# A change to a kernel

A Trainium2 kernel in raw Bass. Each change is traced through the code before it is run; then its result is given, and at the end why.

## The inputs

From the reference program:

~~~python
D_MODEL = 1024
BATCH = 1
SEQ = 512
DEPTH = 2
N_A = max(1, DEPTH // 2)
N_B = DEPTH - N_A
HGRN_HEADS = 8
HGRN_DK = D_MODEL // HGRN_HEADS
HGRN_DV = D_MODEL // HGRN_HEADS
HGRN_FDIM = HGRN_HEADS * HGRN_DK
HGRN_CHUNK = 16
SB_HEADS = 8
SB_HEAD_DIM = 128
SB_DIM = SB_HEADS * SB_HEAD_DIM
SB_QBLOCK = 128
PEER_HEADS = 4
PEER_NKEYS = 128
PEER_N = PEER_NKEYS * PEER_NKEYS
PEER_DK = 256
PEER_TOPK = 16
PEER_TOKEN_BLOCK = 128
NORM_EPS = 1e-6
DEPTH_2 = 1
CONV_CH = 512
CONV_WIDTH = 31
N_HEADS = 8
N_KV_HEADS = 2
HEAD_DIM = 64
WINDOW = 128
ATTN_BLOCK = 128
N_GROUPS = 4
EXPERTS_PER_GROUP = 8
N_EXPERTS = N_GROUPS * EXPERTS_PER_GROUP
EXPERT_TOP_K = 2
D_FF_EXPERT = 512
MOE_BLOCK = 128
Q_DIM = N_HEADS * HEAD_DIM
KV_DIM = N_KV_HEADS * HEAD_DIM
IN_COLS = 2 * CONV_CH + Q_DIM + 2 * KV_DIM + 2 * D_MODEL
_drawn_inputs = setup_inputs
def setup_inputs(seed=0):
    out = dict(first_inputs(seed))
    for name, value in second_inputs(seed + 1).items():
        if name != "x":
            out[name + "_2"] = value
    return out
def setup_inputs(seed=0):
    import zlib
    import numpy as np
    out = dict(_drawn_inputs(seed))
    spreads = {}
    factors = {'norm_mix_g': 3.157,
     'norm_ffn_g': 3.292,
     'hgrn_onorm_g': 2.845,
     'kv_ada_b': 3.149,
     'kv_norm_g': 3.787,
     'ln_conv_g_2': 2.969,
     'ln_conv_b_2': 3.198,
     'sinks_2': 3.951,
     'b_expert_2': 9.667,
     'b_group_2': 3.629}
    for name, (base, spread) in spreads.items():
        noise = np.random.default_rng([zlib.crc32(name.encode()), seed]).standard_normal(out[name].shape)
        drawn = base * np.exp(spread * noise) if base else spread * noise
        out[name] = __import__('jax').numpy.asarray(drawn.astype(out[name].dtype))
    for name, factor in factors.items():
        out[name] = (out[name] * factor).astype(out[name].dtype)
    return out
~~~

## The kernel

This version passes the check below. Parts that the changes do not touch are left out, as marked.

~~~python
import concourse.bass as bass
from concourse import mybir
from contextlib import ExitStack
F32 = mybir.dt.float32
I32 = mybir.dt.int32
U32 = mybir.dt.uint32
ALU = mybir.AluOpType
ACT = mybir.ActivationFunctionType
AXIS_X = mybir.AxisListType.X
P = 128
D = 1024
SEQ = 512
# ... lines 13 to 24 left out
def build_program(nc, A, out):
    ctx = ExitStack()
    with ctx:
        sems = {}
        def sem(name):
            if name not in sems:
                sems[name] = ctx.enter_context(nc.semaphore(name))
            return sems[name]
        REG = TT * D
        layout, at = {}, 0
        for name, words in (("h", REG), ("w0", REG), ("w1", REG), ("moda", 6 * D), ("r0", REG), ("r1", REG),
                            ("r2", REG), ("r3", REG), ("r4", REG), ("r5", REG), ("r6", REG), ("t", 3 * D),
                            ("ident", P), ("ones", P), ("negones", P), ("negtri", P), ("before", P),
                            ("chunk_causal", P), ("not_first", SEQ), ("c_rep", KD * P), ("cols", 128), ("iota", 64),
                            ("tiny", 384)):
            layout[name] = at
            at += words
        WORDS = at
        arena = ctx.enter_context(nc.sbuf_tensor("arena", [P, WORDS], F32))
        psum = ctx.enter_context(nc.psum_tensor("psum", [P, 8, 512], F32))
        def mem(name, off, *dims, parts=(0, P), dt=None):
            pat, step = [], 1
            for d in reversed(dims):
                if isinstance(d, tuple):
                    pat.append([d[0], d[1]])
                    step = d[0] * d[1]
                else:
                    pat.append([step, d])
                    step *= d
            ap = bass.AP(arena, parts[0] * WORDS + layout[name] + off, [[WORDS, parts[1]]] + pat[::-1])
            return ap if dt is None else ap.bitcast(dt)
        def bank(b, off=0, *dims, parts=(0, P)):
            pat, step = [], 1
            for d in reversed(dims or (512,)):
                if isinstance(d, tuple):
                    pat.append([d[0], d[1]])
                    step = d[0] * d[1]
                else:
                    pat.append([step, d])
# ... lines 64 to 105 left out
        def load_weights(sp):
            for i, src in enumerate(stream):
# ... lines 108 to 146 left out
        def enter(eng, n):
            if n:
                for e in ENG:
                    eng.wait_ge(sem(f"left_{e}"), n)
        def leave(eng, who):
            eng.drain().then_inc(sem(f"left_{who}"), 1)
        chained = {"dve": 0, "act": 0, "pool": 0}
        def linker(eng, who):
            def link(ins):
                chained[who] += 1
                ins.then_inc(sem(f"chain_{who}"), 1)
                eng.wait_ge(sem(f"chain_{who}"), chained[who])
# ... lines 159 to 170 left out
        STAGED = lambda at, n: mem("t", 0, P, parts=(at, n))
        ONC = lambda h: mem("tiny", 96 + h, 1)
        def setup_sp(sp):
            for at, n, row in ((48, 8, A["c"][0]), (64, 16, A["ada_b"][0, 0:2 * D]), (80, 8, A["norm_mix_g"][0]),
                               (56, 8, A["hgrn_lb_logits"][0]), (88, 8, A["hgrn_lb_logits"][1])):
                sp.dma_start(STAGED(at, n), row.rearrange("(k p) -> k p", p=P)).then_inc(sem("staged"), 16)
            for j in range(FIRST_CHUNKS):
                mod_load(sp, j)
        def setup_pool(pool):
# ... lines 180 to 196 left out
                               pattern=[[0, SEQ // CHUNK], [1, CHUNK]], channel_multiplier=0)
            pool.affine_select(out=mem("negtri", 0, P), in_=mem("negones", 0, P), compare_op=ALU.is_ge, fill=0.0,
                               base=0, pattern=[[-1, P]], channel_multiplier=1)
            pool.affine_select(out=mem("before", 0, P), in_=ones, compare_op=ALU.is_gt, fill=0.0,
                               base=0, pattern=[[1, P]], channel_multiplier=-1)
            cc = MASK(0, CPT, CHUNK)
            link(pool.affine_select(out=cc, in_=cc, compare_op=ALU.is_ge, fill=0.0, base=0,
                                    pattern=[[-CHUNK, CPT], [0, CHUNK]], channel_multiplier=1))
            link(pool.affine_select(out=cc, in_=cc, compare_op=ALU.is_ge, fill=0.0, base=0,
                                    pattern=[[CHUNK, CPT], [1, CHUNK]], channel_multiplier=-1))
            for q in range(GR):
                link(pool.tensor_copy(mem("cols", 72, 32, parts=(32 * q, 32)), mem("ident", 32 * q, 32, parts=(32 * q, 32))))
            link(pool.memset(NEGMASK, 0.0))
            link(pool.affine_select(out=NEGMASK, in_=NEGMASK, compare_op=ALU.is_gt, fill=NEG, base=0,
                                    pattern=[[1, P]], channel_multiplier=-1))
            for lv in range(1, LEVELS):
                w = CHUNK << (lv - 1)
                n = P // (2 * w)
                view = mem("not_first", lv * P + w, (2 * w, n), w, dt=I32)
                link(pool.memset(view, 1))
                link(pool.affine_select(out=view, in_=view, compare_op=ALU.is_ge, fill=0.0, base=0,
                                        pattern=[[-2 * w, n], [0, w]], channel_multiplier=1))
                link(pool.affine_select(out=view, in_=view, compare_op=ALU.is_ge, fill=0.0, base=w - 1,
                                        pattern=[[2 * w, n], [0, w]], channel_multiplier=-1))
            for q in range(4):
                pool.memset(mem("cols", 121, 1, parts=(32 * q, 1)), 1.0)
            pool.drain().then_inc(sem("consts"), 1)
        def setup_act(act):
            def x_half(half):
                act.dma_start(mem("h", 2 * D * half, 2, D), A["x"][0].rearrange("(t p) d -> p t d", p=P)[:, 2 * half:2 * half + 2])\
                    .then_inc(sem(f"x_in{half}"), 16)
            for at, n, row in ((0, 16, A["kv_ada_b"]), (16, 16, A["ada_b"][1, 0:2 * D]),
                               (32, 8, A["kv_norm_g"]), (40, 8, A["norm_mix_g"][1]), (96, 8, A["hgrn_onorm_g"][0])):
                act.dma_start(STAGED(at, n), row.rearrange("(k p) -> k p", p=P)).then_inc(sem("staged"), 16)
            x_half(0)
            act.dma_start(KEYS_RAW, KEYS0).then_inc(sem("keys_in"), 16)
            act.dma_start(mem("r1", 0, 2 * D, parts=(0, 1)), A["norm_ffn_g"].rearrange("(a l) n -> a (l n)", a=1))\
                .then_inc(sem("gains_in"), 16)
            x_half(1)
            act.wait_ge(sem("columns"), 1)
            act.activation(mem("tiny", 104, KD), mem("tiny", 48, KD), ACT.Silu).then_inc(sem("c_silu"), 1)
            act.wait_ge(sem("lb"), 1)
            act.activation(mem("cols", COL_LB, 8), mem("cols", COL_L0, 8), ACT.Sigmoid).then_inc(sem("lb"), 1)
            act.wait_ge(sem("consts"), 1)
        def setup_dve(dve):
            dve.wait_ge(sem("turned_columns"), 1)
            dve.tensor_copy(mem("tiny", 0, 104), bank(0, 0, 104)).then_inc(sem("columns"), 1)
            dve.wait_ge(sem("columns"), 1)
            dve.tensor_tensor(mem("cols", COL_L0, 8), mem("tiny", 56, 8), mem("tiny", 88, 8), ALU.subtract)\
               .then_inc(sem("lb"), 1)
            dve.wait_ge(sem("c_silu"), 1)
            dve.tensor_copy(mem("tiny", 128, KD, 32), mem("tiny", 104, (1, KD), (0, 32))).then_inc(sem("c_silu"), 1)
            dve.wait_ge(sem("lb"), 2)
            dve.tensor_scalar(mem("cols", COL_OMLB, 8), mem("cols", COL_LB, 8), -1.0, 1.0, ALU.mult, ALU.add)
            dve.wait_ge(sem("consts"), 1)
        def setup_pe(pe):
            pe.wait_ge(sem("ident"), 1)
            pe.wait_ge(sem("staged"), 160)
            pe.transpose(bank(0, 0, 104), STAGED(0, 104), mem("ident", 0, 104, parts=(0, 104))).then_inc(sem("turned_columns"), 1)
            pe.wait_ge(sem("c_silu"), 2)
            pe.wait_ge(sem("consts"), 1)
        def last_norm(scale, ready):
            def act_part(act):
                for t in range(TT):
                    ready(act, t)
                    act.activation(mem("t", 2 * D, D), H(t), ACT.Square,
                                   accum_out=mem("cols", COL_SS + t, 1)).then_inc(sem("norm_sq"), 1)
                    act.wait_ge(sem("norm_sq"), t + 1)
                    act.activation(mem("cols", COL_RMS + t, 1), mem("cols", COL_SS + t, 1), ACT.Sqrt, scale=1.0 / D,
                                   bias=col(COL_EPS)).then_inc(sem("norm_rms"), 1)
            def dve_part(dve):
                link = linker(dve, "dve")
                for t in range(TT):
                    dve.wait_ge(sem("norm_rms"), t + 1)
                    link(dve.reciprocal(mem("cols", COL_RSTD + t, 1), mem("cols", COL_RMS + t, 1)))
                    dve.scalar_tensor_tensor(H(t), H(t), mem("cols", COL_RSTD + t, 1), scale, ALU.mult, ALU.mult)\
                       .then_inc(sem("norm_xn"), 1)
            return dict(act=act_part, dve=dve_part)
        Q2 = 2 * PH
        NS = NSEL // GR
# ... lines 277 to 283 stand in the diff
        ORDERS = [order(16 if w in (1, 2) else 8) for w in range(TILES // 2)]
# ... lines 285 to 299 stand in the diff
        SC_REST = lambda g: mem("t", g * P, P)
        SPREAD = lambda q, *dims: mem("t", D + (q % 2) * 512, *dims)
        LANE = mem("cols", 72, 32)
        TURNED = lambda t, *dims: mem("tiny", 256 + (t % 2) * NSEL, *(dims or (NSEL,)))
        E1 = lambda t, o, *dims: mem("chunk_causal", (t % 2) * NSEL + o, *dims)
        ROWS_V = lambda t, c, n=1: mem("tiny", 128 + (t % 2) * NSEL + c, n, dt=U32)
        small = lambda off, *dims, dt=None: mem("moda", 2 * D + off, *dims, dt=dt)
        O_V, O_I, O_IF, O_BEST, O_FLAT, O_A, O_B, O_AF, O_BF, O_E1, O_E2 = 0, 128, 256, 384, 448, 512, 576, 640, 704, 768, 832
        O_SUM = 896
        par_small = lambda off, t, *dims, dt=None: mem("moda", 4 * D + (t % 2) * 256 + off, *dims, dt=dt)
        O_GATE, O_IDX, O_HID, O_W = 0, 64, 128, 192
        def route_dve(dve, t, link):
            l = t // TT
            V = lambda g, o, n=8: small(O_V + g * PK + o, n)
            I = lambda g, o: small(O_I + g * PK + o, 8, dt=U32)
            if l:
                dve.wait_ge(sem("b_act"), b_act(t >= TT + 2, "sc3"))
            else:
                dve.wait_ge(sem("a_act"), a_act(t >= 2, "sc3" if t else "sc1"))
            for g in range(Q2):
                last = dve.max(V(g, 0), SC(t % TT, g))
            link(last)
            yield
            for half in range(2):
                for g in range(4 * half, 4 * half + 4):
                    dve.max_index(I(g, 0), V(g, 0), SC(t % TT, g))
                    last = dve.match_replace(SC_REST(g), V(g, 0), SC(t % TT, g), -3e38)
                link(last)
                yield
            for g in range(Q2):
                last = dve.max(V(g, 8), SC_REST(g))
            link(last)
            yield
            for g in range(Q2):
                last = dve.max_index(I(g, 8), V(g, 8), SC_REST(g))
            link(last)
            yield
            C1 = lambda h: mem("t", h * 256, 256)
            link(dve.tensor_tensor(mem("t", 0, PH, PK, PK), small(O_V, (2 * PK, PH), (1, PK), (0, PK)),
                                   small(O_V + PK, (2 * PK, PH), (0, PK), (1, PK)), ALU.add))
            dve.tensor_copy(small(O_IF, Q2 * PK), small(O_I, Q2 * PK, dt=U32))
            B = lambda h, o: small(O_BEST + h * PK + o, 8)
            Fl = lambda h, o: small(O_FLAT + h * PK + o, 8, dt=U32)
            for h in range(PH):
                last = dve.max(B(h, 0), C1(h))
            link(last)
            yield
            for h in range(PH):
                dve.max_index(Fl(h, 0), B(h, 0), C1(h))
                last = dve.match_replace(C1(h), B(h, 0), C1(h), -3e38)
            link(last)
            yield
            for h in range(PH):
                last = dve.max(B(h, 8), C1(h))
            link(last)
            gate = par_small(O_GATE, t, PH, PK)
            dve.tensor_tensor(gate, small(O_BEST, PH, PK), small(O_BEST, (PK, PH), (0, PK)), ALU.subtract)\
               .then_inc(sem("best"), 1)
            for h in range(PH):
                last = dve.max_index(Fl(h, 8), B(h, 8), C1(h))
            link(last)
            yield
            dve.tensor_single_scalar(small(O_A, NSEL, dt=U32), small(O_FLAT, NSEL, dt=U32), 4, ALU.logical_shift_right)
            link(dve.tensor_single_scalar(small(O_B, NSEL, dt=U32), small(O_FLAT, NSEL, dt=U32), PK - 1, ALU.bitwise_and))
            dve.tensor_copy(small(O_AF, NSEL), small(O_A, NSEL, dt=U32))
            link(dve.tensor_copy(small(O_BF, NSEL), small(O_B, NSEL, dt=U32)))
            oh = (mem("t", 0, NSEL, PK), mem("t", 0, PH, PK, PK))
            for o_sel, o_out, which in ((O_AF, O_E1, 0), (O_BF, O_E2, 1)):
                link(dve.tensor_tensor(oh[0], small(o_sel, (1, NSEL), (0, PK)), mem("iota", 0, (0, NSEL), (1, PK)), ALU.is_equal))
                link(dve.tensor_tensor(oh[1], oh[1], small(O_IF + which * PK, (2 * PK, PH), (0, PK), (1, PK)), ALU.mult))
                link(dve.tensor_reduce(small(o_out, NSEL) if which else E1(t, 0, NSEL), oh[0], AXIS_X, ALU.add))
                if which == 0:
                    yield
            link(dve.scalar_tensor_tensor(E1(t, 0, NSEL), E1(t, 0, NSEL), float(NKEYS), small(O_E2, NSEL),
                                          ALU.mult, ALU.add))
            if l:
                link(dve.tensor_scalar(E1(t, 0, NSEL), E1(t, 0, NSEL), float(l * NKEYS * NKEYS), None, ALU.add))
            dve.tensor_copy(par_small(O_IDX, t, NSEL, dt=U32), E1(t, 0, NSEL)).then_inc(sem("experts"), 1)
            yield
        U_TAB, V_TAB = (A[n].rearrange("l n d -> (l n) d") for n in ("peer_u", "peer_v"))
        G2 = lambda t, n0=0, n=D: mod((MOD0, MOD1)[t // TT]["g2"], n0, n)
        ACC, XB0 = 4, 6
        TURN = lambda t: (ACC, XB0)[t % 2]
        def gather_pool(pool, v, t, s):
            if s == 0:
                pool.wait_ge(sem("rows_v" if v else "experts"), t + 1)
            if (v, t, s) == (0, 0, 0):
                pool.wait_ge(sem("a_pe"), a_pe(0, "sc3"))
            for p in range(GR // PAIR):
                n = PAIR_NO[v, t, s, p]
                ring_free(pool, n)
                for k in range(PAIR):
# ... lines 392 to 398 stand in the diff
            for p in range(GR // PAIR):
                n = PAIR_NO[0, t, s, p]
                ring_filled(dve, n)
                for k in range(PAIR):
                    row = RING(n, k)
                    last = dve.tensor_tensor_reduce(out=row, in0=row, in1=bank(XB0, 0, D), scale=1.0, scalar=0.0,
                                                    op0=ALU.mult, op1=ALU.add,
                                                    accum_out=par_small(O_HID + s * GR + p * PAIR + k, t, 1))
                last.then_inc(sem("u_used"), 1)
        U_ALL = lambda t: (t + 1) * NS * (GR // PAIR)
        V_ALL = lambda t: (t + 1) * NS
        def x_copy_dve(dve, t):
            if t:
                dve.wait_ge(sem("u_used"), U_ALL(t - 1))
            if t and t % 2 == 0:
                dve.wait_ge(sem("turned"), t)
            if t >= TT:
                dve.wait_ge(sem("b_dve"), b_dve(t >= TT + 2, f"xn{t % 2}"))
            else:
                dve.wait_ge(sem("a_dve"), a_dve(t >= 2, f"xn{t % 2}"))
            dve.tensor_copy(bank(XB0, 0, D), mem("r0", t % TT * D, D)).then_inc(sem("x_copied"), 1)
        def gelu_act(act, t):
            act.wait_ge(sem("u_used"), U_ALL(t))
            act.activation(par_small(O_W, t, NSEL), par_small(O_HID, t, NSEL), ACT.Gelu).then_inc(sem("gelu"), 1)
        def gate_exp_act(act, t):
            gate = par_small(O_GATE, t, NSEL)
            act.wait_ge(sem("best"), t + 1)
            act.activation(gate, gate, ACT.Exp).then_inc(sem("gate_exp"), 1)
        def weights_dve(dve, t, link):
            gate = par_small(O_GATE, t, PH, PK)
            dve.wait_ge(sem("gate_exp"), t + 1)
            link(dve.tensor_reduce(small(O_SUM, PH), gate, AXIS_X, ALU.add))
            link(dve.reciprocal(small(O_SUM, PH), small(O_SUM, PH)))
            link(dve.tensor_tensor(gate, gate, small(O_SUM, (1, PH), (0, PK)), ALU.mult))
            dve.wait_ge(sem("gelu"), t + 1)
            dve.tensor_tensor(par_small(O_W, t, NSEL), par_small(O_W, t, NSEL), par_small(O_GATE, t, NSEL), ALU.mult)\
               .then_inc(sem("weights"), 1)
        def turned_pe(pe, t, b, src):
            for g in range(GR):
                for k in range(GR):
                    last = pe.matmul(bank(b, g * NS, NS, parts=(32 * k, 32)), lhsT=mem("ident", 32 * g, 32),
                                     rhs=src(k), start=True, stop=True)
            return last
        def turn_rows_pe(pe, t):
            pe.wait_ge(sem("experts"), t + 1)
            if t >= 2:
                pe.wait_ge(sem("acc_used"), t - t % 2)
            turned_pe(pe, t, ACC + t % 2, lambda k: E1(t, k, (GR, NS))).then_inc(sem("turn_rows"), 1)
        def turn_rows_dve(dve, t):
            dve.wait_ge(sem("turn_rows"), t + 1)
            dve.tensor_copy(ROWS_V(t, 0, NSEL), bank(ACC + t % 2, 0, NSEL)).then_inc(sem("rows_v"), 1)
        def turn_pe(pe, t):
            pe.wait_ge(sem("weights"), t + 1)
            if t % 2 == 0:
                pe.wait_ge(sem("rows_v"), t + 1)
            if t % 2:
                pe.wait_ge(sem("u_used"), U_ALL(t))
            turned_pe(pe, t, TURN(t), lambda k: par_small(O_W + k, t, (GR, NS))).then_inc(sem("turn_mm"), 1)
        def turn_dve(dve, t):
            dve.wait_ge(sem("turn_mm"), t + 1)
            dve.tensor_copy(TURNED(t), bank(TURN(t), 0, NSEL)).then_inc(sem("turned"), 1)
        def spread_dve(dve, t, q):
            dve.wait_ge(sem("turned"), t + 1)
            g = 4 * t + q
            if g >= 2:
                dve.wait_ge(sem("v_used"), 4 * (g - 1))
            dve.tensor_tensor(SPREAD(q, GR, GR, 32), mem("tiny", 256 + (t % 2) * NSEL + 4 * q, (NS, GR), (1, GR), (0, 32)),
                              mem("cols", 72, (0, GR), (0, GR), (1, 32)), ALU.mult).then_inc(sem("spread"), 1)
        def sum_pe(pe, t, s):
            if s == 0 and t:
                pe.wait_ge(sem("acc_used"), t)
            if s % 4 == 0:
                pe.wait_ge(sem("spread"), t * 4 + s // 4 + 1)
            pairs = [PAIR_NO[1, t, s, p] for p in range(GR // PAIR)]
            for n in pairs:
                ring_filled(pe, n)
            for half in range(2):
                for g in range(GR):
                    last = pe.matmul(bank(ACC + half, 0, 512, parts=(32 * g, 32)),
                                     lhsT=mem("t", D + (s // 4 % 2) * 512 + (g * GR + s % 4) * 32, 32),
                                     rhs=RING(pairs[g // PAIR], g % PAIR)[:, half * 512:(half + 1) * 512],
# ... lines 480 to 493 left out
        SIX = ["sh1", "sc1", "g1", "sh2", "sc2", "g2"]
        ROW_NO = {j: ROW_NAMES.index(n) * 2 + h for j, (n, h) in enumerate(CHUNKS) if n in ROW_NAMES}
        rows_before = lambda j: sum(i < j for i in ROW_NO)
# ... lines 497 to 501 left out
        def mod_source(j):
# ... lines 503 to 505 left out
            l, at = (0, SIX.index(n[:-2])) if n[-2:] == "_0" else (1, SIX.index(n))
            return w_cols(ada[l], 1024 * at + 512 * h), A["ada_b"][l:l + 1, 1024 * at + 512 * h:1024 * at + 512 * h + 512]
        FIRST_CHUNKS = 4
        MOD_W = lambda j: mem(("r5", "r6", "r3", "r2")[j] if j < FIRST_CHUNKS else ("r5", "r6")[j % 2], 0, KD, 512)
        MOD_ACC = lambda j: mem("r0", 2 * D + 512 * (j % 2), 512)
        MOD_ROW = lambda j: mem(("r0", "r1")[j // 2 % 2], 3 * D + 512 * (j % 2), 512, parts=(0, 1))
        MOD_GAIN = lambda j: mem("r1", D * (CHUNKS[j][0] == "sc2") + 512 * CHUNKS[j][1], 512, parts=(0, 1))
# ... lines 513 to 515 left out
        def mod_load(eng, j):
            eng.dma_start(MOD_W(j), mod_source(j)[0]).then_inc(sem(f"mod_w{j % 2}" if j >= FIRST_CHUNKS else f"mod_first{j}"), 16)
        def mod_arrived(eng, j):
            if j >= FIRST_CHUNKS:
                eng.wait_ge(sem(f"mod_w{j % 2}"), 16 * ((j - FIRST_CHUNKS) // 2 + 1))
            else:
                eng.wait_ge(sem(f"mod_first{j}"), 16)
# ... lines 523 to 543 left out
        def mod_stored(eng, j):
            eng.wait_ge(sem(f"mod_stored{j % 4}"), 16 * sum(i <= j and i % 4 == j % 4 for i in ROW_NO))
        def mods_stored(eng):
            for j in sorted(ROW_NO)[-4:]:
                mod_stored(eng, j)
        def mod_acc_dve(dve, j, link):
            if j >= 2:
                dve.wait_ge(sem("mod_mm"), j - 1)
            if BY_PE[j]:
                dve.wait_ge(sem("mod_part"), sum(BY_PE[:j + 1]))
# ... lines 554 to 584 left out
        def mod_out_dve(dve, j, link):
# ... lines 586 to 590 left out
            if j in ROW_NO:
                dve.wait_ge(sem(f"mod_bias{j % 4}"), 16 * sum(i <= j and i % 4 == j % 4 for i in ROW_NO))
# ... lines 593 to 607 left out
        A_REGION = {("X", 0): ("r2", 0), ("F", 0): ("r2", 2 * D), ("C", 0): ("r3", 0), ("Q", 0): ("r3", 2 * D),
                    ("KN", 0): ("r4", 0), ("V", 0): ("r4", 2 * D), ("X", 1): ("r5", 0), ("F", 1): ("r5", 2 * D),
                    ("C", 1): ("r6", 0), ("Q", 1): ("r6", 2 * D), ("KN", 1): ("r0", 2 * D), ("V", 1): ("r1", 2 * D)}
# ... lines 611 to 635 left out
        A_PE = [["kt0", "kt1"] * (hf == 0) + four("turn") + four("f") + four("q") + four("v") + four("g") + [f"s{lv}{j}" for lv in range(LEVELS) for j in range(4)]
# ... lines 637 to 753 left out
        QUERY_W = mem("r4", 0, KD, 512)
# ... lines 755 to 757 left out
        SKTA = lambda g, n=P: mem("r1", 2 * D + g * P, n)
# ... lines 759 to 868 left out
        def first_act(act, hf):
# ... lines 870 to 881 left out
            for k in range(KD):
                if k % 2 == 0:
                    on_pe(f"turn{k // 2}")
# ... lines 885 to 947 left out
        def lead_act(act, on_pe, on_dve, on_self, did):
# ... lines 949 to 972 left out
            def scores(i):
                for a in range(2):
                    on_pe(f"sc{2 * i + a}")
                    did(act.activation(mem("r1", i * D + a * 512, 512), bank((2, 1)[a]), ACT.Copy))
# ... lines 977 to 1183 left out
        def tail_act(act, hf, on_pe, on_dve, on_self, did, junk, xa, qr):
# ... lines 1185 to 1205 left out
            for i in range(4):
                did(act.activation(mem("r1", (2 * hf + i // 2) * D + (i % 2) * 512, 512), bank(i), ACT.Copy))
# ... lines 1208 to 1231 left out
        VT = lambda n, h: mem("r6", n * D + h * P, P)
        QR = lambda hf, g, o=0, n=256: mem("r1", hf * 2 * D + g * 256 + o, n)
# ... lines 1234 to 1236 left out
        AW = lambda hf, h, o=0, n=256: mem("r1", hf * 2 * D + (h % 2) * D + o, n)
# ... lines 1238 to 1242 left out
        B_PE = (four("turn") + four("k") + four("v") + four("q") + by_head("av", "cs", "z") + four("o") + four("turn_2_")
# ... lines 1244 to 1250 left out
        def block_pe(pe, hf):
# ... lines 1252 to 1259 left out
            turned_both_pe(pe, lambda i, k: mem("r1", (2 * hf + i) * D + k * P, P), did)
# ... lines 1261 to 1307 left out
        def block_act(act, hf):
# ... lines 1309 to 1325 left out
            for i in range(2):
                t = 2 * hf + i
                on_self(f"rs_{i}")
                did(act.activation(mem("r1", t * D, D), H(t), ACT.Copy, scale=mem("cols", COL_RSTD + t, 1)))
            for k in range(KD):
                if k % 2 == 0:
                    on_pe(f"turn{k // 2}")
# ... lines 1333 to 1339 left out
            for i in range(4):
                on_pe(f"v{i}")
                did(act.activation(mem("r6", (2 * hf + i % 2) * D + (i // 2) * 512, 512), bank(i), ACT.Copy))
# ... lines 1343 to 1366 left out
            yield from tail_act(act, hf, on_pe, on_dve, on_self, did, lambda i: mem("r1", (2 * hf + i) * D, D),
# ... lines 1368 to 1395 left out
        CV = lambda c, o, n: mem("r6", c * PADW + o, n)
        K_2 = lambda t0, n, parts=(0, P): mem("r6", CC * PADW + t0, n, parts=parts)
        V_2 = lambda blk, c0=0, n=P: mem("r6", CC * PADW + 5 * P + blk * P + c0, n)
        C_SMALL = CC * PADW + 10 * P
        CCOL = lambda c, r, n=1: mem("r6", C_SMALL + c * CROWS + r, n)
        st2 = lambda off, h, n=2: mem("r6", C_SMALL + 136 + (h % 2) * 64 + off, n)
        SINKS = lambda h=0, n=1: mem("r6", C_SMALL + 264 + h, n)
        MIX2C = lambda k=0, n=1: mem("r6", C_SMALL + 272 + k, n)
# ... lines 1404 to 1406 left out
        X6 = lambda hf, k, o=0, n=256: mem("r1", hf * 2 * D + k * 256 + o, n)
        Y2 = lambda hf, c, n=256: mem("r0", hf * 2 * D + c * 256, n)
        QO = lambda hf, j, o=0, n=256, parts=(0, P): mem("r0", hf * 2 * D + D + j * 256 + o, n, parts=parts)
        S2 = lambda hf, h, o=0, *dims: mem("r1", (h % 2) * 512 + o, *(dims or (512,)))
        PT2 = lambda hf, h, o=0, n=512: mem("r1", D + (h % 2) * 512 + o, n)
# ... lines 1412 to 1423 left out
        beside = lambda order, at: [n for j in range(AH + 2) for n in
                                    [f"{name}{j - lag}" for lag, name in order[:at] if 0 <= j - lag < AH] + GATES2[j:j + 1]
                                    + [f"{name}{j - lag}" for lag, name in order[at:] if 0 <= j - lag < AH]]
        PE_HEADS = ((0, "z"), (1, "tr"), (2, "av"))
        ACT_HEADS = ((1, "pt"), (2, "oe"), (0, "ex"))
        C_PE = [(four("turn") + ["g0", "g1", "a0", "a1", "q0", "q1", "kk", "vv"] + heads
# ... lines 1430 to 1596 left out
        def second_act(act, hf):
# ... lines 1598 to 1601 left out
            def rms(i, name, junk="r1"):
# ... lines 1603 to 1613 left out
            if hf == 0:
                act.wait_ge(sem("conv_tr"), 1)
                act.activation(mem("r6", C_SMALL, CC * CROWS), bank(0, 0, CC * CROWS), ACT.Copy).then_inc(sem("conv_cols"), 1)
# ... lines 1617 to 1620 left out
            for k in range(KD):
                if k % 2 == 0:
                    on_pe(f"turn{k // 2}")
# ... lines 1624 to 1702 left out
        def second_dve(dve, hf, link):
# ... lines 1704 to 1708 left out
            def taps(seg):
                done = sum(n for s, n in TAP_SEGS[hf].items() if s < seg)
# ... lines 1711 to 1719 left out
            if hf == 0:
                dve.wait_ge(sem("c_const"), 16 * C_LOADS)
                dve.wait_ge(sem("window"), 1)
                dve.memset(mem("r6", 0, (PADW, CC), CW - 1), 0.0)
# ... lines 1724 to 1743 left out
            for b in range(2):
                on_pe(f"a{b}")
                on_act(f"g{b}")
                did(dve.tensor_tensor(mem("r6", 2 * b * PADW + CW - 1 + 256 * hf, (PADW, 2), 256), bank(2 + b, 0, 2, 256),
# ... lines 1748 to 1820 left out
        def second_loads(act):
# ... lines 1822 to 1826 left out
            for i, name in enumerate(("b_dw_2", "ln_conv_g_2", "ln_conv_b_2")):
# ... lines 1828 to 1845 left out
        def segs_at(w, s):
            if w in (1, 2):
                return sum(seg_step(i) == s for i in range(SEGS))
            if w == 0:
                return sum(first_step(i) == s for i in range(A_SEGS))
            return sum(seg2_step(i) == s for i in range(SEGS2))
# ... lines 1852 to 1858 left out
        def rows_pe(pe):
# ... lines 1860 to 1865 left out
            for s, _ in enumerate(first_pe(pe, 0)):
# ... lines 1867 to 1870 left out
            for w in range(TILES // 2):
# ... lines 1872 to 1878 left out
                for s in range(STEPS):
# ... lines 1880 to 1886 left out
                    for _ in range(segs_at(w, s)):
                        next(block)
            for _ in second_pe(pe, 1):
                pass
        def rows_act(act):
# ... lines 1892 to 1894 left out
            for w in range(TILES // 2):
# ... lines 1896 to 1905 left out
                for s in range(STEPS):
# ... lines 1907 to 1914 left out
                    for _ in range(segs_at(w, s)):
                        next(block)
            for _ in second_act(act, 1):
                pass
        def rows_dve(dve):
            link = linker(dve, "dve")
            block = first_dve(dve, 0, link)
            next(block)
# ... lines 1923 to 1927 left out
            beside = list(BESIDE_ROUTE.values())
            for s in range(1, A_SEGS):
# ... lines 1930 to 1933 left out
                next(block)
            for n, _ in enumerate(route_dve(dve, 0, link)):
# ... lines 1936 to 1939 left out
            for w in range(TILES // 2):
# ... lines 1941 to 1947 left out
                for s in range(STEPS):
# ... lines 1949 to 1966 left out
                    for _ in range(segs_at(w, s)):
                        next(block)
                    for t in slices_at(w, s):
                        if t not in routes:
                            routes[t] = route_dve(dve, t, link)
                        next(routes[t], None)
# ... lines 1973 to 2013 left out
        def route2_pe(pe):
            pe.wait_ge(sem("chosen"), 1)
            for t in range(TT):
                for u in range(t + 1):
                    pe.matmul(bank(4, t * NE, NE), lhsT=mem("before", 0, P) if u == t else ones,
# ... lines 2019 to 2083 left out
        EREGS = ("r2", "r3", "r4", "r6", "r1", "r5", "w1")
# ... lines 2085 to 2175 left out
        def n_blocks(eng):
            return eng.value_load(m2(M_TOT, 1, dt=I32)[0:1], min_val=NE, max_val=MAXB)
# ... lines 2178 to 2254 left out
        nothing = lambda eng: None
        PHASES = []
        def phase(pe=nothing, act=nothing, dve=nothing, pool=nothing):
            PHASES.append(dict(pe=pe, act=act, dve=dve, pool=pool))
# ... lines 2259 to 2275 left out
        def _(pe):
            for n, p in enumerate(PHASES):
# ... lines 2278 to 2281 left out
        def _(act):
            for n, p in enumerate(PHASES):
# ... lines 2284 to 2287 left out
        def _(dve):
            for n, p in enumerate(PHASES):
# ... lines 2290 to 2293 left out
        def _(pool):
            for n, p in enumerate(PHASES):
# ... lines 2296 to 2320 left out
~~~

## The check

Each version is built for the chip and then run in the instruction-level simulator with its race detector on. The run must end, and the outputs must be finite and agree with the reference within bounds. A version can fail by a data race, a semaphore race, a deadlock, NaN or inf, wrong values, a read of memory that it has not written, or a refusal by the build. The simulator fills memory that was never written with NaN and refuses most reads of bytes that still belong to an earlier tile.

## Change 1, to the kernel above

~~~diff
--- before.py
+++ after.py
@@ -277,7 +277,8 @@
         PAIR = 2
         NR = 6
         TILES = 2 * TT
-        RING = lambda n, k: mem(("r2", "r4", "r3")[n % NR // 2], (n % 2 * PAIR + k) * D, D)
+        RING_AT = [("r2", 0), ("r2", 2 * D), ("r4", 0), ("r4", 2 * D), ("r3", 0), ("r3", 2 * D), ("r1", 0), ("r1", 2 * D), ("r6", 2 * D)]
+        RING_MORE = [[6], [7, 8], [6], [7]]
         order = lambda alone: ([(0, 0, s) for s in range(NS)] + [(0, 1, s) for s in range(alone)]
                                + [step for s in range(NS - alone) for step in ((1, 0, s), (0, 1, alone + s))]
                                + [(1, 0, s) for s in range(NS - alone, NS)] + [(1, 1, s) for s in range(NS)])
@@ -285,15 +286,30 @@
         SUM_AT = lambda w, s: ORDERS[w].index((1, 0, s))
         PAIRS = [(v, 2 * w + b, s, p) for w in range(TILES // 2) for v, b, s in ORDERS[w] for p in range(GR // PAIR)]
         PAIR_NO = {key: n for n, key in enumerate(PAIRS)}
+        def ring_slots():
+            turn, slots, quarter = list(range(NR)), [], -1
+            for v, t, s, p in PAIRS:
+                if t // 2 != quarter:
+                    quarter = t // 2
+                    turn = [b for b in turn if b < NR] + RING_MORE[quarter]
+                slots.append(turn.pop(0))
+                turn.append(slots[-1])
+            return slots
+        SLOT = ring_slots()
+        RING = lambda n, k: mem(RING_AT[SLOT[n]][0], RING_AT[SLOT[n]][1] + k * D, D)
         def ring_free(pool, n):
-            if n >= NR:
-                v, t, s, p = PAIRS[n - NR]
+            before = [m for m in range(n) if SLOT[m] == SLOT[n]]
+            t = PAIRS[n][1]
+            if SLOT[n] >= NR and not any(PAIRS[m][1] // 2 == t // 2 for m in before):
+                pool.wait_ge(sem("experts"), t // 2 * 2 + 2)
+            if before:
+                v, t, s, p = PAIRS[before[-1]]
                 if v:
                     pool.wait_ge(sem("v_used"), t * NS + s + 1)
                 else:
                     pool.wait_ge(sem("u_used"), (t * NS + s) * 2 + p + 1)
         def ring_filled(eng, n):
-            eng.wait_ge(sem(f"ring{n % NR}"), 16 * PAIR * (n // NR + 1))
+            eng.wait_ge(sem(f"ring{SLOT[n]}"), 16 * PAIR * sum(SLOT[m] == SLOT[n] for m in range(n + 1)))
         SK_RAW = mem("r3", 0, Q2, P)
         SKT = lambda g, n=1: mem("r3", D + g * P, n * P)
         SC = lambda t, g: mem("r1", t * D + g * P, P)
@@ -392,7 +408,7 @@
                     q = p * PAIR + k
                     at = ROWS_V(t, q * NS + s) if v else par_small(O_IDX + s * GR + q, t, 1, dt=U32)
                     pool.indirect_dma_start(RING(n, k), None, (U_TAB, V_TAB)[v], bass.IndirectOffsetOnAxis(ap=at, axis=0))\
-                        .then_inc(sem(f"ring{n % NR}"), 16)
+                        .then_inc(sem(f"ring{SLOT[n]}"), 16)
         def dots_dve(dve, t, s):
             if s == 0:
                 dve.wait_ge(sem("x_copied"), t + 1)
~~~

### Trace

1. The hunks in order.
 - `RING` used to map pair n to `n % NR` over r2, r4, r3. The new `RING_AT` lists nine slots of 2D words: 0-5 as before, 6 = r1[0,2D), 7 = r1[2D,4D), 8 = r6[2D,4D). `RING_MORE` adds [6], [7, 8], [6], [7] for quarters 0-3.
 - `ring_slots`, `SLOT` and the new `RING` rotate the slots quarter by quarter.
 - `ring_free` looks up the last pair in the same slot. On the first use of an extra slot in a quarter it also waits on `experts`.
 - `ring_filled` counts the pairs in the slot so far and waits on `ring{SLOT[n]}`. ring6, ring7 and ring8 are new.
 - The gather's `then_inc` uses the same name.

2. Sizes. REG = TT*D, and the region offsets reach 3D, so a region is 4D. `(2*D) + k*D` with k = 0, 1 ends at 4D. Slots 0-5 give r2, r2+2D, r4, r4+2D, r3, r3+2D, the same as `(n % 2 * PAIR + k) * D`. All accesses stay in bounds. The operands are SBUF tiles of the same shape, legal for the Pool DMA, VectorE and TensorE. The arena does not grow.

3. Slot order by hand. O_A, O_B and the other blocks step by 64, so NSEL = 64. The 32-partition groups give GR = 4, so NS = 16, with two pairs per step. Quarter 0 has turn = [0..6]: step 0 takes slots 0, 1; step 1 takes 2, 3; step 2 takes 4, 5; step 3 takes n = 6 → slot 6 and n = 7 → slot 0. Quarter 0 has 64 steps, so 128 pairs. At n = 128 slot 6 is dropped and the base six keep their rotated order, followed by 7 and 8. Pairs 6 and 7 of that quarter, again step 3, take slots 7 and 8. Each slot is used by one pair at a time.

4. Do semaphore counts agree? Slot 6 first fills at n = 6, and two DMAs add 32 to ring6. `16 * PAIR * 1` = 32. Its next pair is n = 13, which waits for 64. Before that refill, `ring_free` waits for n = 6's `u_used`: v = 0, t = 0, s = 3, p = 0 gives 3*2+0+1 = 7. The seventh increment is that pair's last dot. The Trainium skill's DMA page warns that in-flight DMAs sharing a semaphore can fill each other's count. Here both must land for 32, and no later pair of the slot is issued before its consumer has finished. The counts hold, also across quarters, where `before` still holds old pairs (slot 6 in quarter 2, slot 7 in quarter 3).

5. Memory of slot 6 in quarter 0. `SC(t, g)` puts tiles 0 and 1 at r1[0,2D). Route 0 and route 1 read both tiles' scores through `max`, `max_index` and `match_replace`, all ahead of the `experts` increment on the linked chain. Waiting for experts ≥ 2 therefore orders n = 6's write after both. The first half block's `("V", 1)` sits at r1+2D, and tiles 2 and 3's scores are at (2*hf + i//2)*D = 2D and 3D, clear of slot 6. `MOD_GAIN` shares r1[0,2D), but those chunks' times are left out.

6. Slots 7 and 8 in quarter 1. The wait is for experts ≥ 4, after route 3. Route 3 waits for `a_act` "sc3" of hf = 1, near the end of the A block, which held Q at r6+2D and V at r1+2D. Block hf = 0 then writes r6 at (i % 2)*D and r1 at t*D, t = 0, 1, clear of both slots. Block hf = 1 writes r1[2D,4D) and r6[2D,4D), but only after `on_self("rs_i")` from H(2) and H(3), which need the finished sums of tiles 2 and 3. That data dependence puts the last slot 7 and 8 reads first, as far as the printed lines go.

7. Quarters 2 and 3. Slot 6 waits for experts ≥ 6 while block hf = 1 works in r1[2D,4D). Slot 7 waits for experts ≥ 8 while second hf = 0 uses `X6(0)`, `S2` and `PT2`, all in r1[0,2D). r6 is left alone there. `second_loads` is mostly left out. No overlap shows in the printed lines.

8. The new wait and who satisfies it. For n = 6: t = 0, so `pool.wait_ge(sem("experts"), 0 // 2 * 2 + 2)`, which is experts ≥ 2. The only increment is the last instruction of `route_dve`, one per tile. The second belongs to tile 1. When is route 1 issued on VectorE? `for n, _ in enumerate(route_dve(dve, 0, link))` runs route 0 only, before the `w` loop. Route 1 appears inside the step loop: `if t not in routes: routes[t] = route_dve(dve, t, link)` then `next(routes[t], None)`.

9. How many slices does route 1 need? Its yields: after the first max, 1; two halves, 3; second max, 4; second max_index, 5; best 8, 6; match_replace, 7; second best, 8; one-hot for which = 0, 9; the final one, 10. The `experts` increment is issued in the tenth `next`. The old gathers first needed experts = 2 at `gather_pool(…, 0, 1, 0)`, step 16, since `ORDERS[0]` starts with sixteen steps (0, 0, s). Ten slices fit in steps 0-15 at one per step.

10. What does VectorE meet before that? The dots of (0, 0, 3) call `ring_filled(dve, 6)`: wait ring6 ≥ 32. Those increments come from the gather into slot 6, which Pool cannot issue until experts ≥ 2. VectorE's queue is strict FIFO (the Trainium skill's PSUM page), so a wait for ring6 ahead of route 1's last slice blocks that slice. The slices come after the step's other work in the loop body. With dots in their own step, all ten slices would have to be issued in steps 0, 1 and 2. At one per step, three have been issued, and the tenth would come at step 9. The cycle is: VectorE waits for ring6, Pool waits for experts = 2, and experts = 2 sits behind VectorE's wait.

11. Could the schedule avoid this? `slices_at` and the lines that call `dots_dve` are left out. A schedule with more than three slices of route 1 per step, or with dots lagging by seven steps, would escape. The old code asked for neither. Quarter 1 repeats the question: slot 7 at its step 3 needs experts = 4. Route 3 writes `par_small` of parity 1, so it must follow tile 1's weights, which need all of (0, 1, s), ending at step 39 of quarter 0. It may or may not be complete by then.

12. Weighing. Bounds, counts and region reuse close on the printed lines. The fault met first is the early wait for experts ≥ 2 at n = 6, only three steps into the loop that also issues route 1 in ten slices. The forecast is a stop at VectorE's ring6 wait and Pool's experts wait, less than certain because the slice schedule is unprinted. If the schedule is front-loaded, the riskiest access is the slot 6 gather over tile 1's scores, and the same `experts` wait closes it.

Verdict before the run: it deadlocks (chance of passing: 40 in 100).

### Result

The version deadlocked.

~~~text
DeadlockException: Deadlock detected!
simulate(): machine quiescent with 64 timeline(s) still parked — deadlock:
  core 0 I-10515: parked on SemWait { wait: SyncWait { sync_type: semaphore, id: 144, ant_name: Some("ring6"), wait_mode: sem_ge_imm, wait_value: Some(32), wait_reg: None }, receive_overhead_ns: 7 }
  core 0 I-13799: parked on SemWait { wait: SyncWait { sync_type: semaphore, id: 138, ant_name: Some("experts"), wait_mode: sem_ge_imm, wait_value: Some(2), wait_reg: None }, receive_overhead_ns: 8 }
  core 0 I-1461: parked on SemWait { wait: SyncWait { sync_type: semaphore, id: 138, ant_name: Some("experts"), wait_mode: sem_ge_imm, wait_value: Some(2), wait_reg: None }, receive_overhead_ns: 29 }
[cut]
~~~

## Trying a fix

Steps 8 to 10 found it: `ring6` ≥ 32 is the wait of pair 6's dots, `experts` ≥ 2 that of pair 6's `ring_free` and, likely, of `turn_rows_pe`; the list is cut. Extra slots must join at `(0, 2w+1, 0)`, where `gather_pool` already waits for that count, in every quarter.

~~~diff
--- before.py
+++ after.py
@@ -292,5 +292,7 @@
                 if t // 2 != quarter:
                     quarter = t // 2
-                    turn = [b for b in turn if b < NR] + RING_MORE[quarter]
+                    turn = [b for b in turn if b < NR]
+                if (v, t % 2, s, p) == (0, 1, 0, 0):
+                    turn += RING_MORE[quarter]
                 slots.append(turn.pop(0))
                 turn.append(slots[-1])
~~~

No gather now waits for `experts` earlier than in the passing kernel, and every slot returns after at least six pairs, so no wait for a consumer is stricter. `SLOT` still feeds both waits and increments, so the counts agree. The risk is the end of a quarter: left-out lines, such as the `junk="r1"` squares, may write slot 6 after the even tile's sum while the odd tile's rows are there. Chance of passing: 70 in 100.

The patched version passed the check.

The pass confirms that the new join point breaks the cycle; the patched version was not run on a chip. The patch cures the fault and keeps the extra slots out of the rotation for each quarter's first 32 pairs: counted from 0, the first pair in one is the quarter's pair 38, where change 1 had pair 6. "must join" is too strong: a later join would avoid this cycle too, and no run shows quarters 1 to 3 need it. The forecast's quarter-end risk guessed at left-out lines; no fault showed there.

## Why change 1 failed

The rule that decides is that an in-order queue cannot pass a wait, so an increment issued behind that wait must not be what the wait depends on. It is in the code's order, with the strict FIFO queues from the Trainium skill's PSUM page. Before change 1, no gather needed both tiles' routes before step 16. A chip would hang too: neither VectorE nor Pool can pass its wait (not run).

The trace in hindsight. The forecast was right and by the right cause. Steps 8 to 10 decided it, and their numbers hold when recounted, step 10's for the one slice per step that it assumes. Step 3's "the other blocks step by 64" is not so for `O_V`, `O_I` and `O_IF`, which step by 128; `NSEL` = 64 stands.

Step 11 rested on the left-out `slices_at` and dots placement; the result shows that the schedule was not front-loaded enough. The patched version does not test step 11's quarter 1 question, because it joins slots 7 and 8 only at `(0, 3, 0)`. Steps 5 to 7, on reuse of r1 and r6, leaned partly on left-out lines; the pass gives no sign of a fault there for the later placements.

To carry over. When a change adds a wait to a queue or moves one earlier, find the in-order queue on which the increment is issued, and check that no wait ahead of it there depends, directly or through other queues, on anything that the waiting queue issues after its own wait.
